# A change to a kernel

A Trainium2 kernel in Tile. Each change is traced through the code before it is run; then its result is given, and at the end why.

## The inputs

From the reference program:

~~~python
D_MODEL = 1024
BATCH = 1
SEQ = 512
DEPTH = 1
DEC_BATCH = 1
DEC_SEQ = 1024
PAST_LEN = 128
D_RNN = D_MODEL
N_LRU_HEADS = 8
LRU_BLOCK = D_RNN // N_LRU_HEADS
LRU_C = 8.0
CONV_A_WIDTH = 4
CONV_A_LEFT = 2
D_FNET = D_MODEL // 2
N_FNET_GROUPS = 4
FNET_GROUP = D_FNET // N_FNET_GROUPS
D_FF = 2816
CONV_F_WIDTH = 3
CONV_F_LEFT = 1
N_MOD = 6
RMS_EPS = 1e-6
D_IN = 2 * D_RNN + D_FNET + 2 * D_MODEL
kernel_name = "hybrid_rglru_fnet_convffn_encoder"
_drawn_inputs = setup_inputs
def setup_inputs(seed: int = 0) -> dict:
    key = jax.random.key(seed)
    ks = jax.random.split(key, 32)
    f32 = jnp.float32
    nrm = lambda k, shape, scale: jax.random.normal(k, shape, f32) * scale
    p = jax.random.uniform(ks[13], (DEPTH, 2, D_RNN), f32, 0.9, 0.999)
    return {
        'x_prompt': nrm(ks[0], (BATCH, SEQ, D_MODEL), 1.0),
        'x_sample': nrm(ks[1], (DEC_BATCH, DEC_SEQ, D_MODEL), 1.0),
        'c_prompt': nrm(ks[2], (BATCH, D_MODEL), 1.0),
        'c_sample': nrm(ks[3], (DEC_BATCH, D_MODEL), 1.0),
        'w_ada': nrm(ks[4], (DEPTH, D_MODEL, N_MOD * D_MODEL), D_MODEL ** -0.5),
        'b_ada': nrm(ks[5], (DEPTH, N_MOD * D_MODEL), 0.02),
        'g_pre_mix': 1.0 + nrm(ks[6], (DEPTH, D_MODEL), 0.02),
        'w_in': nrm(ks[7], (DEPTH, D_MODEL, D_IN), D_MODEL ** -0.5),
        'conv_w': nrm(ks[8], (DEPTH, CONV_A_WIDTH, D_RNN), CONV_A_WIDTH ** -0.5),
        'conv_b': nrm(ks[9], (DEPTH, D_RNN), 0.02),
        'w_lru_a': nrm(ks[10], (DEPTH, 2, N_LRU_HEADS, LRU_BLOCK, LRU_BLOCK), LRU_BLOCK ** -0.5),
        'b_lru_a': nrm(ks[11], (DEPTH, 2, D_RNN), 0.02),
        'w_lru_x': nrm(ks[12], (DEPTH, 2, N_LRU_HEADS, LRU_BLOCK, LRU_BLOCK), LRU_BLOCK ** -0.5),
        'b_lru_x': nrm(ks[14], (DEPTH, 2, D_RNN), 0.02),
        'lru_lambda': jnp.log(p) - jnp.log1p(-p),
        'w_a_out': nrm(ks[15], (DEPTH, D_RNN, D_MODEL), D_RNN ** -0.5),
        'w_b_out': nrm(ks[16], (DEPTH, D_FNET, D_MODEL), D_FNET ** -0.5),
        'w_o': nrm(ks[17], (DEPTH, D_MODEL, D_MODEL), D_MODEL ** -0.5),
        'g_post_mix': 1.0 + nrm(ks[18], (DEPTH, D_MODEL), 0.02),
        'g_pre_ffn': 1.0 + nrm(ks[19], (DEPTH, D_MODEL), 0.02),
        'w_up': nrm(ks[20], (DEPTH, D_MODEL, 2 * D_FF), D_MODEL ** -0.5),
        'ffn_conv_w': nrm(ks[21], (DEPTH, CONV_F_WIDTH, 2 * D_FF), CONV_F_WIDTH ** -0.5),
        'ffn_conv_b': nrm(ks[22], (DEPTH, 2 * D_FF), 0.02),
        'w_down': nrm(ks[23], (DEPTH, D_FF, D_MODEL), D_FF ** -0.5),
        'g_post_ffn': 1.0 + nrm(ks[24], (DEPTH, D_MODEL), 0.02),
    }
def setup_inputs(seed=0):
    import zlib
    import numpy as np
    out = dict(_drawn_inputs(seed))
    spreads = {}
    factors = {'g_pre_mix': 4.285,
     'conv_b': 2.863,
     'b_lru_a': 8.0,
     'b_lru_x': 8.0,
     'g_post_mix': 5.209,
     'g_pre_ffn': 13.772,
     'ffn_conv_b': 16.051,
     'g_post_ffn': 20.907}
    for name, (base, spread) in spreads.items():
        noise = np.random.default_rng([zlib.crc32(name.encode()), seed]).standard_normal(out[name].shape)
        drawn = base * np.exp(spread * noise) if base else spread * noise
        out[name] = __import__('jax').numpy.asarray(drawn.astype(out[name].dtype))
    for name, factor in factors.items():
        out[name] = (out[name] * factor).astype(out[name].dtype)
    return out
~~~

## The kernel

This version passes the check below. Parts that the changes do not touch are left out, as marked.

~~~python
import math
from contextlib import ExitStack
import numpy as np
import concourse.bass as bass
import concourse.tile as tile
from concourse import mybir
from concourse._compat import with_exitstack
F32 = mybir.dt.float32
F32R = mybir.dt.float32r
AF = mybir.ActivationFunctionType
ALU = mybir.AluOpType
PSUM = bass.MemoryType.PSUM
DRAM = bass.MemoryType.DRAM
D = 1024
KT = D // 128
HEADS = 8
# ... lines 17 to 23 stand in the diff
BIG_BUFS = 40
# ... lines 25 to 30 stand in the diff
V_BLRU = 40
V_LAM = 72
V_GPM = 88
V_GOM = 96
V_GPF = 104
V_GOF = 112
V_BADA = 120
V_FW = 168
V_FB = 300
V_C = 344
V_END = 360
class Seq:
    def __init__(self, name, idx, n, x, y):
        self.name, self.idx, self.n, self.x, self.y = name, idx, n, x, y
        self.nf = 1024 // n
# ... lines 46 to 53 stand in the diff
        self.raw = self.hi = self.lo = None
class Step:
    def __init__(self, mm=None, post=None, unit=None, pre=None, loads=()):
        self.mm, self.post, self.unit, self.pre, self.loads = mm, post, unit, pre, loads
class Enc:
    def __init__(self, ctx, tc, a, outs):
        self.tc, self.nc, self.a = tc, tc.nc, a
        self.const = ctx.enter_context(tc.tile_pool(name="const", bufs=1))
        self.sb = ctx.enter_context(tc.tile_pool(name="sb", bufs=1))
        self.psp = ctx.enter_context(tc.tile_pool(name="psp", bufs=4, space=PSUM))
# ... lines 64 to 71 left out
    def nm(self, s):
        self.uid += 1
        return f"{s}{self.uid}"
    def big(self, shape, dtype=F32, name="b"):
        return self.sb.tile(shape, dtype, tag="big", bufs=BIG_BUFS, name=self.nm(name))
    def small(self, cols=1):
        return self.sb.tile([128, cols], F32, tag="small", bufs=32, name=self.nm("sm"))
    def ps(self, shape):
        return self.psp.tile(shape, F32, tag="ps", bufs=4, name=self.nm("ps"))
    def dram(self, shape, name):
        return self.dr.tile(shape, F32, tag=name, name=name)
    def split(self, hi, lo, src, act=False, keep=None):
        nc = self.nc
        if act:
            nc.scalar.activation(out=hi, in_=src, func=AF.Copy)
        else:
            nc.vector.tensor_copy(hi, src)
        nc.vector.tensor_tensor(out=lo, in0=src[:, 0:keep], in1=hi[:, 0:keep].bitcast(F32), op=ALU.subtract)
    def split_all(self, pairs):
        nc = self.nc
        for out, src in pairs:
            nc.scalar.activation(out=out[:, 0, :], in_=src, func=AF.Copy)
        for out, src in pairs:
            nc.vector.tensor_tensor(out=out[:, 1, :], in0=src, in1=out[:, 0, :].bitcast(F32), op=ALU.subtract)
    def load_unit(self, u):
        u.raw = self.sb.tile([128, u.cols], F32, tag="raw", bufs=RAW_BUFS, name=self.nm("raw"))
        self.nc.sync.dma_start(out=u.raw, in_=u.src)
    def prep_unit(self, u):
        hl = self.sb.tile([128, 2, u.cols], F32R, tag="hl", bufs=HL_BUFS, name=self.nm("hl"))
        u.hi, u.lo = hl[:, 0, :], hl[:, 1, :]
        src = u.raw
        if u.mix:
            nc = self.nc
            src = self.big([128, u.cols], name="wb")
            ab = u.raw[:, 0:512].rearrange("p (s c) -> p s c", s=2)
# ... lines 107 to 114 left out
        self.split(u.hi, u.lo, src, act=u.on_act)
    def defer(self, fn, d):
        self.late.append((self.now + d, fn))
    def begin(self, steps):
        self.steps = steps
        self.units = [s for s in steps if s.unit is not None or s.pre is not None]
        self.ld = self.pp = self.rl = 0
# ... lines 122 to 163 left out
    def mmul(self, *args, **kw):
        self.nc.tensor.matmul(*args, **kw)
    def trans(self, *args):
        self.nc.tensor.transpose(*args)
    def passes(self, u, xh, xl):
        return ((u.hi, xh), (u.hi, xl), (u.lo, xh))
    def fm_mm(self, outs, u, col0, xh, xl, first=True, last=True):
        nk = len(xh)
        for k in range(nk):
            for q, (w, x) in enumerate(self.passes(u, xh, xl)):
                for out, cols in outs:
                    self.mmul(
                        out, lhsT=w[:, col0 + k * 128:col0 + (k + 1) * 128], rhs=x[k][:, cols],
                        start=(first and k == 0 and q == 0), stop=(last and k == nk - 1 and q == 2))
    def km_mm(self, outs, lhs, u, nk, ncol, first, last):
        for j in range(nk):
            for o, out in enumerate(outs):
                lh, ll = lhs(j, o)
                w = slice(j * ncol, (j + 1) * ncol)
                for q, (l, r) in enumerate(((lh, u.hi), (lh, u.lo), (ll, u.hi))):
# ... lines 184 to 194 stand in the diff
            u = Unit(table[m], KT * 128, on_act=on_act)
# ... lines 196 to 210 stand in the diff
        self.mhalf = self.const.tile([128, 1], F32, name="mhalf")
        self.halfb = self.const.tile([128, 32], F32, name="halfb")
        self.k2 = self.const.tile([128, 16], F32, name="k2")
        self.nk4 = self.const.tile([128, 16], F32, name="nk4")
        self.mod = self.const.tile([128, 6, 2, 8], F32, name="mod")
        self.gs = self.const.tile([128, 2, 2, 8], F32, name="gs")
        self.gtg = self.const.tile([128, 2, 2, 8], F32, name="gtg")
        self.cact = self.const.tile([128, 8, 16, 2], F32, name="cact")
        nc.sync.dma_start(out=self.vec, in_=a["vec"])
        nc.sync.dma_start(out=self.ident, in_=a["ident"])
    def setup_vec(self):
# ... lines 222 to 225 left out
        odd = self.odd.bitcast(F32).rearrange("p (k o) -> p k o", o=2)
# ... lines 227 to 233 left out
        src = sc.rearrange("p (k o s) -> p k o s", o=1, s=2).to_broadcast([128, 8, 16, 2])
# ... lines 235 to 238 left out
        ab, e, den, s, q, pl = (self.small(16) for _ in range(6))
# ... lines 240 to 254 left out
    def cond_step(self):
        nc = self.nc
        raw = []
        def ld():
            for s in range(2):
                raw.append(self.big([128, 1024], name="c"))
                nc.sync.dma_start(out=raw[s], in_=self.a["c"][s:s + 1, :].to_broadcast([128, 1024]))
        def post():
            for s in range(2):
                t = self.cvec[s] = self.big([128, 1024], name="cs")
                nc.scalar.activation(out=t, in_=raw[s], func=AF.Tanh, scale=0.5)
                nc.vector.scalar_tensor_tensor(out=t, in0=t, scalar=1.0, in1=raw[s], op0=ALU.add, op1=ALU.mult)
            raw.clear()
        return Step(loads=[ld], post=post)
    def ada_steps(self, job):
        nc = self.nc
        box = {}
        def ld(k):
            def f():
                box[k] = self.big([128, 1024], name="ada")
                nc.sync.dma_start(out=box[k], in_=self.a["w_adaT"][job - 2, k])
            return f
        def dot(k, s):
            def f():
                w = box.pop(k) if s else box[k]
                out = w if s else self.big([128, 1024], name="adap")
                nc.vector.scalar_tensor_tensor(
                    out=out, in0=w, scalar=0.5, in1=self.cvec[s], op0=ALU.mult, op1=ALU.mult,
                    accum_out=self.mod[:, job, s, k:k + 1])
            return f
        def out():
            bias = self.vec[:, V_BADA + job * 8:V_BADA + job * 8 + 8]
            sub, kind = divmod(job, 3)
# ... lines 288 to 299 left out
        steps = [Step(loads=[] if s else [ld(k)], post=dot(k, s)) for k in range(8) for s in range(2)]
# ... lines 301 to 306 left out
        ps = self.ps([16, 128])
        self.trans(ps, self.gtg[:, sub].rearrange("p s k -> p (s k)"), self.ident)
        sb = self.sb.tile([16, 128], F32, tag="gaterow", bufs=1, name=self.nm("gr"))
# ... lines 310 to 312 left out
    def gate_steps(self, sq, sub, box):
        def ld():
            box["gate"] = self.big([128, 1024], name="gate")
            src = self.grow[sub].rearrange("(s k) c -> s (k c)", s=2)[sq.idx:sq.idx + 1, :]
            self.nc.sync.dma_start(out=box["gate"], in_=src.to_broadcast([128, 1024]))
        return [Step(post=ld)]
    def fold_loads(self):
        nc = self.nc
        nc.sync.dma_start(out=self.fold, in_=self.a["fold"])
        tiles = []
        for g in range(4):
            tiles.append(self.big([128, 1024], name="wxbt"))
            nc.sync.dma_start(out=tiles[g], in_=self.a["wxbT"][g])
        return tiles
    def fold_in(self, tiles, out, ks):
# ... lines 328 to 345 stand in the diff
        ss = self.small()
        rs = self.small()
        xn = self.big([128, 1024], name="xn")
        nc.scalar.activation(out=xn, in_=x, func=AF.Square, accum_out=ss)
        self.rstd(rs, ss)
        def scale():
            if later:
                nc.scalar.activation(out=xn, in_=x, func=AF.Copy, scale=rs[:, 0:1])
            else:
                nc.vector.tensor_scalar(out=xn, in0=x, scalar1=rs[:, 0:1], scalar2=None, op0=ALU.mult)
        if later:
            self.defer(scale, 1)
        else:
            scale()
# ... lines 360 to 365 left out
    def h_steps(self, sq, src, sub, box, quads=False):
# ... lines 367 to 369 left out
        rows = []
        def ld(t):
            def f():
                x = self.big([128, 1024], name="x")
                nc.sync.dma_start(out=x, in_=src[t * 128:(t + 1) * 128, :])
                rows.append(x)
            return f
        def norm(t):
            return lambda: xn.append(self.norm_rows(rows[t], True))
        def tr(g):
            def f():
                ps = self.ps([128, sq.nf, sq.n])
                for i in range(sq.nf):
                    k = g * sq.nf + i
                    for t in range(sq.tt):
# ... lines 385 to 412 stand in the diff
                    self.split(t[:, 0, :], t[:, 1, :], h[:, 0, c * 512:(c + 1) * 512])
                    box.setdefault((g // 4, c), []).append(t)
            return f
        a = [Step(loads=[ld(t)], post=norm(t)) for t in range(sq.tt)]
        b = [Step(mm=tr(g)) for g in range(sq.groups)]
        return a, b
    def lead_in(self, sq, src, jobs, hb, sizes):
        nc, a = self.nc, self.a
        hb["hi"], hb["lo"] = [], []
        x, xn, ada, w, ps, tr, sb = [], [], {}, {}, {}, {}, {}
        parts = [(sum(sizes[:i]), nk) for i, nk in enumerate(sizes)]
        def load(q):
            k0, nk = parts[q]
            cols = slice(k0 * 128, (k0 + nk) * 128)
# ... lines 427 to 437 left out
        def split_w(q, j, wait=False):
            cols = sq.nf * parts[q][1] * 128
# ... lines 440 to 449 left out
        def ada_mm(q):
# ... lines 451 to 455 left out
            tiles = ada.pop(q)
# ... lines 457 to 466 left out
        def ada_out(q):
            k0, nk = parts[q]
# ... lines 469 to 471 left out
            rows = sb.pop(q)
# ... lines 473 to 487 left out
        def turn(q, i):
            k0, nk = parts[q]
# ... lines 490 to 495 left out
        def modulate(q, i, then=None):
            k0, nk = parts[q]
            nk = min(2, nk - i)
            h = self.big([128, nk, 512], name="h")
            hi = self.big([128, nk, 512], F32R, name="hh")
            lo = self.big([128, nk, 512], F32R, name="hl")
            t = tr.pop((q, i))
            for f in range(nk):
                k = k0 + i + f
                nc.scalar.activation(
                    out=h[:, f, :], in_=t[:, f, :], func=AF.Identity,
                    scale=self.gs[:, 0, sq.idx, k:k + 1], bias=self.mod[:, 0, sq.idx, k:k + 1])
            for f in range(nk):
                self.split(hi[:, f, :], lo[:, f, :], h[:, f, :])
                hb["hi"].append(hi[:, f, :])
# ... lines 511 to 516 stand in the diff
            nc.sync.dma_start(out=x[t], in_=src[t * 128:(t + 1) * 128, :])
        load(0)
        self.setup_vec()
        load(1)
        wxf = []
        for t in range(4):
            xn.append(self.norm_rows(x[t], False))
# ... lines 524 to 533 left out
        for q, (k0, nk) in enumerate(parts):
# ... lines 535 to 562 left out
    def conv_a(self, sq, ps, g, box):
# ... lines 564 to 566 left out
        for f in range(sq.nf):
            m = g * sq.nf + f
            w = self.vec[:, V_CONVW + 4 * m:V_CONVW + 4 * m + 4]
            nc.scalar.activation(
                out=xc[:, f, :], in_=ps[:, f, :], func=AF.Identity, scale=w[:, 2:3],
                bias=self.vec[:, V_CONVB + m:V_CONVB + m + 1])
# ... lines 573 to 580 left out
        hi = self.big([128, sq.nf, n], F32R, name="xch")
        lo = self.big([128, sq.nf, n], F32R, name="xcl")
        self.split(hi, lo, xc)
        box[g] = (xc, hi, lo)
    def lru_step(self, sq, g, box, hs):
        nc = self.nc
        n, nf = sq.n, sq.nf
        cols = nf * 512
        u = Unit(self.a["w_lru_" + sq.name][g], cols)
        th = {}
        def mm():
            xc, hi, lo = box[g]
            for d in range(2):
                for ty in range(2):
# ... lines 595 to 599 left out
                    for f in range(nf):
                        b = (d * 2 + ty) * 8 + g * nf + f
                        nc.scalar.activation(out=t[:, f, :], in_=ps[:, f, :], func=AF.Tanh, scale=0.5,
                                             bias=self.halfb[:, b:b + 1])
                    th[d, ty] = t
            for d in range(2):
                r = th[d, 0]
                ea = self.big([128, nf, n], name="ea")
                for f in range(nf):
                    k = d * 8 + g * nf + f
                    nc.scalar.activation(out=ea[:, f, :], in_=r[:, f, :], func=AF.Exp,
                                         scale=self.nk4[:, k:k + 1], bias=self.nk4[:, k:k + 1])
                    nc.scalar.activation(out=r[:, f, :], in_=r[:, f, :], func=AF.Tanh,
                                         scale=self.k2[:, k:k + 1], bias=self.k2[:, k:k + 1])
# ... lines 614 to 626 left out
        def s3():
# ... lines 628 to 640 left out
            box.pop(g)
        def post():
            self.defer(s1, 0)
            self.defer(s2, 1)
            self.defer(s3, 1)
        return Step(mm=mm, post=post, unit=u)
    def spill_post(self, dst):
        def post(ps):
            t = self.big(list(ps.shape), name="sg")
            self.nc.scalar.activation(out=t, in_=ps, func=AF.Tanh, scale=0.5)
            self.defer(lambda: self.nc.sync.dma_start(out=dst, in_=t.rearrange("p f n -> p (f n)")), 1)
        return post
    def mix_heads(self, sq, hb, hs, sig, lead=0):
        xh, xl = (lambda: hb["hi"]), (lambda: hb["lo"])
        xc = {}
# ... lines 656 to 662 stand in the diff
            jobs.append(("w_xa", g, lambda ps, g=g: self.conv_a(sq, ps, g, xc)))
            jobs.append(fill.pop(0))
            if g:
                jobs += [g - 1, fill.pop(0)]
        jobs += fill[:1] + [sq.groups - 1] + fill[1:]
        steps = []
        for j in jobs[lead:]:
            if isinstance(j, int):
                steps.append(self.lru_step(sq, j, xc, hs))
# ... lines 672 to 674 left out
    def ya_steps(self, sq, hb, hs, yb):
        nc = self.nc
        steps = []
        yb["hi"], yb["lo"] = [], []
        def post(ps, g):
            gl = self.big([128, sq.nf, sq.n], name="gl")
            nc.scalar.activation(out=gl, in_=ps, func=AF.Gelu_apprx_tanh)
            nc.vector.scalar_tensor_tensor(out=gl, in0=hs[g], scalar=0.5, in1=gl, op0=ALU.mult, op1=ALU.mult)
            hs.pop(g)
            hi = self.big([128, sq.nf, sq.n], F32R, name="yh")
            lo = self.big([128, sq.nf, sq.n], F32R, name="yl")
            self.split(hi, lo, gl, act=True)
            for f in range(sq.nf):
                yb["hi"].append(hi[:, f, :])
                yb["lo"].append(lo[:, f, :])
# ... lines 690 to 780 stand in the diff
                        for o in range(2):
                            z[name, o] = self.big([128, 2, nch * HALF], F32R, name="z")
                        if len(cols) == 3:
                            z["edge"] = self.big([96, nch * HALF], F32R, name="ze")
                    at = slice(c * HALF, (c + 1) * HALF)
                    if len(cols) == 3:
# ... lines 787 to 793 stand in the diff
                steps.append(Step(mm=mm, unit=u, post=post))
        steps[-1].post, last = None, steps[-1].post
        def done():
            last()
            pq.clear()
        steps[-1].post = done
        return steps
    def merge_steps(self, sq, yb, z, sig, mg):
        nc = self.nc
        n, nf = sq.n, sq.nf
        nch = n // 512
        mid = n // 2
        steps = []
        for g in range(sq.groups):
            box = {}
            def ld(w, g=g, box=box):
                def f():
                    box[w] = self.big([128, nf, n], name="sg")
                    nc.sync.dma_start(out=box[w].rearrange("p f n -> p (f n)"), in_=sig[w, g])
                return f
            def mm_b(u, f, box=box):
                if f == 0:
                    box["u"], box["v"] = self.ps([128, 2, 512]), self.ps([128, 2, 512])
                for key, name, c0 in (("u", "cos", 0), ("v", "sin", 256)):
                    outs = []
                    for c in range(nch):
# ... lines 820 to 828 stand in the diff
                            self.mmul(out, lhsT=u.hi[0:96, 512:640], rhs=z["edge"][:, cols], start=False, stop=True)
            def join(g=g, box=box):
                if "m" in box and "y" in box:
                    m = mg[g] = box.pop("m")
                    nc.vector.tensor_tensor(out=m, in0=m, in1=box.pop("y"), op=ALU.add)
            def post_b(box=box, join=join):
                vs = self.big([128, 2, HALF], name="vs")
                y = self.big([128, nf, n], name="yb")
                uu, vv = box.pop("u"), box.pop("v")
                nc.scalar.activation(out=vs, in_=vv[:, :, 0:HALF], func=AF.Copy)
                if nf == 1:
                    nc.vector.tensor_tensor(
                        out=y[:, 0, 0:2 * HALF].rearrange("p (b c) -> p b c", b=2), in0=uu[:, :, 0:HALF], in1=vs,
                        op=ALU.add)
                    for b, lo, hi in ((0, 1, HALF), (1, HALF, mid)):
# ... lines 844 to 878 left out
    def rows_steps(self, sq, table, act, gate, src, dst, last=False, fsrc=None):
        nc = self.nc
        nku = table.shape[1]
        steps = []
        for t0 in range(0, sq.tt, 4):
# ... lines 884 to 899 left out
                    def mm(u=u, ku=ku, hold=hold, box=box):
                        if ku == 0:
                            box["ps"] = [self.ps([128, 2, 512]) for _ in range(2)]
                        outs = [box["ps"][o // 2][:, o % 2, :] for o in range(4)]
                        hi, lo = hold.pop("x")
                        def lhs(j, o):
                            return hi[:, j, o * 128:(o + 1) * 128], lo[:, j, o * 128:(o + 1) * 128]
                        self.km_mm(outs, lhs, u, 2, 512, ku == 0, ku == nku - 1)
# ... lines 908 to 910 left out
                            def f():
                                act[k] = self.big([128, 1, 1024], name="fq")
                                nc.sync.dma_start(out=act[k][:, 0, :], in_=fsrc[k])
# ... lines 914 to 917 left out
                            def f():
                                xres[o] = self.big([128, 1024], name="xr")
                                nc.sync.dma_start(out=xres[o], in_=src[(t0 + o) * 128:(t0 + o + 1) * 128, :])
# ... lines 921 to 950 left out
                    def post(half=half, evict=evict, finish=finish):
                        evict((0, 1))
                        evict((2, 3))
                        if half == 1:
                            for o in range(4):
                                self.defer(finish(o), o // 2 + 1)
# ... lines 957 to 964 left out
                                        def lhs(j, _):
                                            sl = slice(o * 128, (o + 1) * 128)
                                            return hi[:, j, sl], lo[:, j, sl]
# ... lines 968 to 978 left out
        steps = []
# ... lines 980 to 1000 left out
                def f():
                    for key in keys:
                        x = self.big([128, 2, 512], F32R, name="hx")
                        self.split(x[:, 0, :], x[:, 1, :], box[key], act=True)
                        hb.setdefault(key, []).append(x)
                return f
            def both(join=join, sums=sums):
                join()
                sums()
# ... lines 1010 to 1013 left out
        steps = []
        table = self.a["w_up"]
# ... lines 1016 to 1018 left out
                def f():
                    box[key] = self.big([128, 1024], name="cf")
                    nc.scalar.activation(
                        out=box[key], in_=c, func=AF.Identity, scale=self.vec[:, V_FW + 3 * m + 1:V_FW + 3 * m + 2],
                        bias=self.vec[:, V_FB + m:V_FB + m + 1])
                return f
            def tap(c, m, key, t):
                def f():
                    o, i = (slice(1, 1024), slice(0, 1023)) if t == 0 else (slice(0, 1023), slice(1, 1024))
                    nc.vector.scalar_tensor_tensor(
                        out=box[key][:, o], in0=c[:, i], scalar=self.vec[:, V_FW + 3 * m + t:V_FW + 3 * m + t + 1],
                        in1=box[key][:, o], op0=ALU.mult, op1=ALU.add)
# ... lines 1031 to 1043 left out
                ps = box["ps"] = self.ps([128, 1, 1024])
# ... lines 1045 to 1102 left out
            def mm(i, x, ps, half, b=b, w=w):
                def f():
                    if i in (0, 2):
                        b[ps] = self.ps([128, 2, 512])
                    hi, lo = w.pop(i)
                    for j in range(KT // 2):
                        for q, (l, r) in enumerate(((hi, 0), (hi, 1), (lo, 0))):
                            self.mmul(
                                b[ps][:, half, :], lhsT=l[:, j * 128:(j + 1) * 128], rhs=hb[x][j][:, r, :],
                                start=(i < 4 and j == 0 and q == 0), stop=(i in (1, 4, 5, 6) and j == KT // 2 - 1 and q == 2), skip_group_check=True)
                return f
# ... lines 1114 to 1168 left out
    def up_steps(self, sq, hb, fo):
        nc = self.nc
        steps = []
        xh, xl = (lambda: hb["hi"]), (lambda: hb["lo"])
        for g in range(FT // sq.nf):
# ... lines 1174 to 1182 left out
            steps += self.fm_steps(sq, self.a["w_up"], range(FT + g * sq.nf, FT + (g + 1) * sq.nf), xh, xl, post_g,
                                   on_act=True)
            steps += self.fm_steps(sq, self.a["w_up"], range(g * sq.nf, (g + 1) * sq.nf), xh, xl, post_v,
                                   on_act=True)
# ... lines 1187 to 1200 left out
def place(main, side, at):
    out = []
    side = list(side)
    at = sorted(at)
# ... lines 1205 to 1211 left out
def encoder(ctx: ExitStack, tc: tile.TileContext, a, outs):
    nc = tc.nc
    e = Enc(ctx, tc, a, outs)
    p, s = e.p, e.s
    x2 = {q.name: e.dram([q.n, D], "x2" + q.name) for q in (p, s)}
    sig = {q.name: {(w, g): e.dram([128, 1024], f"sg{q.name}{w}{g}") for w in range(2) for g in range(q.groups)}
           for q in (p, s)}
    with tc.manual_schedule():
        e.setup()
        h1 = {"p": {}, "s": {}}
        h2 = {"p": {}, "s": {}}
        hs = {q: {} for q in "ps"}
        yb = {q: {} for q in "ps"}
        pq = {q: {} for q in "ps"}
        z = {q: {} for q in "ps"}
        mg = {q: {} for q in "ps"}
        gate = {(q, i): {} for q in "ps" for i in range(2)}
# ... lines 1229 to 1235 stand in the diff
        first, heads = e.mix_heads(p, h1["p"], hs["p"], sig["p"], lead=3)
        side = [e.cond_step()] + e.ada_steps(2) + [Step(), Step()] + e.gate_steps(p, 0, gate["p", 0])
        steps = mix(p, heads)
        ya = len(steps) - 10
        sa, sbt = e.h_steps(s, a["x_sample"], 0, h1["s"])
        steps += weave(e.merge_steps(p, yb["p"], z["p"], sig["p"], mg["p"]), sa, 1, 1)
        steps = place(steps, side, [ya - 10] + [ya + i // 2 for i in range(16)] + [ya + 10] + [ya + 22] * 9)
        steps += weave(e.rows_steps(p, a["w_o"], mg["p"], gate["p", 0], a["x_prompt"], x2["p"]), sbt, 0, 1)
        _, heads = e.mix_heads(s, h1["s"], hs["s"], sig["s"])
        steps += place(mix(s, heads), e.ada_steps(3) + e.ada_steps(4), [*range(28), *range(36, 46)])
# ... lines 1246 to 1249 left out
        steps += weave(e.up_steps(p, h2["p"], fo["p"]),
                       e.ada_steps(5) + [Step()] * 2 + e.gate_steps(p, 1, gate["p", 1]), 2, 1)
        sa, sbt = e.h_steps(s, x2["s"], 1, h2["s"], quads=True)
        steps += weave(e.rows_steps(p, a["w_down"], fo["p"], gate["p", 1], x2["p"], outs[0]),
                       sa + sbt, 0, 1)
        fs = e.dram([FT, 128, 1024], "fs")
        steps += place(e.up_quads(s, h2["s"], fs, 3), e.quad_sums(h2["s"]), [0, 1, 2, 2, 3, 3, 4, 4])
        steps += weave(e.rows_steps(s, a["w_down"], fo["s"], gate["s", 1], x2["s"], outs[1], last=True, fsrc=fs),
                       e.gate_steps(s, 1, gate["s", 1]), 4, 1)
        e.begin(steps)
        e.lead_in(p, a["x_prompt"], first, h1["p"], (2, 2, 2, 2))
        e.emit()
# ... lines 1262 to 1268 stand in the diff
    out = []
# ... lines 1270 to 1289 stand in the diff
    return np.ascontiguousarray(w.reshape(k // 128, 128, m // 128, 128).transpose(2, 1, 0, 3)).reshape(m // 128, 128, k)
def _km(w):
    k = w.shape[0]
    v = w.reshape(k // 256, 2, 128, 2, 512).transpose(3, 0, 2, 1, 4)
    return np.ascontiguousarray(v).reshape(2, k // 256, 128, 1024)
def _cols(v):
    return np.ascontiguousarray(v).reshape(-1, 128).T
def layouts(i):
    f = {k: np.asarray(v) for k, v in i.items()}
# ... lines 1299 to 1301 left out
    o["wxbT"] = np.ascontiguousarray(wi[:, 2048:2560].T).reshape(4, 128, 1024)
    o["w_ga"], o["w_gb"] = _fm(wi[:, 2560:3584]), _fm(wi[:, 3584:4608])
    o["w_up"] = _fm(f["w_up"][0])
    o["w_a"] = _fm(f["w_a_out"][0])
    o["w_o"] = _km(f["w_o"][0])
    o["w_down"] = _km(f["w_down"][0])
    lru = np.stack([f["w_lru_a"][0], f["w_lru_x"][0]], 1).transpose(2, 3, 0, 1, 4).reshape(HEADS, 128, 512)
    o["w_lru_s"] = np.ascontiguousarray(lru)
# ... lines 1310 to 1321 stand in the diff
    o["w_adaT"] = np.ascontiguousarray(f["w_ada"][0][:, 2048:].T).reshape(4, 8, 128, 1024)
    o["c"] = np.concatenate([f["c_prompt"], f["c_sample"]])
    c = np.stack([f["c_prompt"][0], f["c_sample"][0]], -1).reshape(8, 128, 2).transpose(1, 0, 2).reshape(128, 16)
    parts = [
        f["conv_w"][0].reshape(4, 8, 128).transpose(2, 1, 0).reshape(128, 32),
        _cols(f["conv_b"][0]),
        np.stack([f["b_lru_a"][0], f["b_lru_x"][0]], 1).reshape(32, 128).T,
        f["lru_lambda"][0].reshape(16, 128).T,
        _cols(f["g_pre_mix"][0]), _cols(f["g_post_mix"][0]), _cols(f["g_pre_ffn"][0]), _cols(f["g_post_ffn"][0]),
        f["b_ada"][0].reshape(48, 128).T,
        f["ffn_conv_w"][0].reshape(3, 44, 128).transpose(2, 1, 0).reshape(128, 132),
        f["ffn_conv_b"][0].reshape(44, 128).T,
        c,
    ]
    o["vec"] = np.ascontiguousarray(np.concatenate(parts, 1))
# ... lines 1337 to 1341 left out
def kernel(**inputs):
# ... lines 1343 to 1349 left out
    outs = [nc.dram_tensor(f"out_{i}_dram", (n, D), F32, kind="ExternalOutput").ap() for i, n in enumerate((512, 1024))]
# ... lines 1351 to 1355 left out
~~~

## The check

Each version is built for the chip and then run in the instruction-level simulator with its race detector on. The run must end, and the outputs must be finite and agree with the reference within bounds. A version can fail by a data race, a semaphore race, a deadlock, NaN or inf, wrong values, a read of memory that it has not written, or a refusal by the build. The simulator fills memory that was never written with NaN and refuses most reads of bytes that still belong to an earlier tile. Tile gives a tile its slot at its first write; tiles of one tag take their slots in the order in which the code first writes them, while other ready work may be reordered; a deadlock over slots is found when the kernel is built.

## Change 1, to the kernel above

~~~diff
--- before.py
+++ after.py
@@ -17,7 +17,8 @@
 DFF = 2816
 FT = DFF // 128
 GRP = 4
-NPQ = 516
+NPQ = 512
+NCOS = 260
 HALF = 258
 WIDE = 1032
 EPS = 1e-6
@@ -25,6 +26,7 @@
 RAW_BUFS = 3
 HL_BUFS = 4
 AHEAD = 3
+PAIR_AHEAD = 2
 LOAD_AHEAD = 5
 V_CONVW = 0
 V_CONVB = 32
@@ -46,8 +48,7 @@
         self.tt = n // 128
         self.chunks = n // 512
         self.groups = KT // self.nf
-        self.mirror = n == 1024
-        self.pq_tiles = self.tt // 2 if self.mirror else self.tt
+        self.pq_tiles = self.tt // 2
 class Unit:
     def __init__(self, src, cols, mix=False, on_act=False, whole=True):
         self.src, self.cols, self.mix, self.on_act, self.whole = src, cols, mix, on_act, whole
@@ -184,11 +185,10 @@
                     self.mmul(
                         out, lhsT=l, rhs=r[:, w],
                         start=(first and j == 0 and q == 0), stop=(last and j == nk - 1 and q == 2))
-    def fm_chunks(self, sq, ps, f, mirror=False):
-        n = sq.n
-        cols = [slice(0, 512), slice(n, n // 2, -1) if mirror else slice(512, 1024)]
-        return [(ps[:, f, c * 512:(c + 1) * 512], cols[c]) for c in range(sq.chunks)]
-    def fm_steps(self, sq, table, tiles, xh, xl, post, on_act=False, mirror=False):
+    def fm_chunks(self, sq, ps, f):
+        cols = [slice(c * 512, (c + 1) * 512) for c in range(sq.chunks)]
+        return [(ps[:, f, c], c) for c in cols]
+    def fm_steps(self, sq, table, tiles, xh, xl, post, on_act=False):
         box = {}
         steps = []
         for f, m in enumerate(tiles):
@@ -196,15 +196,16 @@
             def mm(u=u, f=f):
                 if f == 0:
                     box["ps"] = self.ps([128, sq.nf, sq.n])
-                self.fm_mm(self.fm_chunks(sq, box["ps"], f, mirror), u, 0, xh(), xl())
+                self.fm_mm(self.fm_chunks(sq, box["ps"], f), u, 0, xh(), xl())
             steps.append(Step(mm=mm, unit=u))
         steps[-1].post = lambda: post(box.pop("ps"))
         return steps
     def setup(self):
         nc, a = self.nc, self.a
+        self.hrow = {q.name: self.dram([KT, 128, q.n], "hrow" + q.name) for q in (self.p, self.s)}
         self.wxb = self.dram([KT, 128, NPQ], "wxb")
         self.ident = self.const.tile([128, 128], F32, name="ident")
-        self.fold = self.const.tile([128, 130], F32, name="fold")
+        self.fold = self.const.tile([128, 128], F32, name="fold")
         self.vec = self.const.tile([128, V_END], F32, name="vec")
         self.ones = self.const.tile([128, 128], F32, name="ones")
         self.odd = self.const.tile([1, HALF], F32R, name="odd")
@@ -328,18 +329,17 @@
         nc = self.nc
         for k in ks:
             ps = self.ps([128, 2, 512])
-            v = ps[:, :, 0:260].rearrange("p h (g c) -> p h g c", g=2)
+            v = ps[:, 0, :].rearrange("p (g c) -> p g c", g=4)
             for g in range(4):
                 self.mmul(
-                    v[:, g // 2, g % 2, :], lhsT=tiles[g][:, k * 128:(k + 1) * 128], rhs=self.fold,
+                    v[:, g, :], lhsT=tiles[g][:, k * 128:(k + 1) * 128], rhs=self.fold,
                     start=True, stop=True)
             w = self.big([128, NPQ], name="wxf")
             nc.scalar.activation(
-                out=w[:, 0:256].rearrange("p (h g c) -> p h g c", h=2, g=2), in_=v[:, :, :, 0:64], func=AF.Copy)
+                out=w[:, 0:252].rearrange("p (g c) -> p g c", g=4), in_=v[:, :, 0:63], func=AF.Copy)
             nc.scalar.activation(
-                out=w[:, 260:516].rearrange("p (h g c) -> p h g c", h=2, g=2), in_=v[:, :, :, 64:128], func=AF.Copy)
-            nc.vector.tensor_copy(
-                w[:, 256:260].rearrange("p (h g c) -> p h g c", h=2, g=2), v[:, :, :, 128:129])
+                out=w[:, 260:512].rearrange("p (g c) -> p g c", g=4), in_=v[:, :, 65:128], func=AF.Copy)
+            nc.vector.tensor_copy(w[:, 252:260].rearrange("p (a g) -> p g a", a=2), v[:, :, 63:65])
             out.append(w)
     def norm_rows(self, x, later):
         nc = self.nc
@@ -385,28 +385,24 @@
                         self.trans(
                             ps[:, i, t * 128:(t + 1) * 128], xn[t][:, k * 128:(k + 1) * 128], self.ident)
                 n = sq.n
-                mirror = sq.mirror and sub == 0
-                w = n + 2 if mirror else n
-                h = self.big([128, sq.nf, w], name="h")
-                parts = [(slice(0, 512), slice(0, 512)), (slice(513, 1025), slice(1023, 511, -1))]
+                h = self.big([128, sq.nf, n], name="h")
                 for i in range(sq.nf):
                     k = g * sq.nf + i
-                    for o, src in parts if mirror else [(slice(0, n), slice(0, n))]:
-                        nc.scalar.activation(
-                            out=h[:, i, o], in_=ps[:, i, src], func=AF.Identity,
-                            scale=self.gs[:, sub, sq.idx, k:k + 1], bias=self.mod[:, 3 * sub, sq.idx, k:k + 1])
-                if mirror:
-                    nc.vector.tensor_copy(h[:, 0, 512:513], h[:, 0, 1024:1025])
-                    w = n + 1
+                    nc.scalar.activation(
+                        out=h[:, i, 0:n], in_=ps[:, i, :], func=AF.Identity,
+                        scale=self.gs[:, sub, sq.idx, k:k + 1], bias=self.mod[:, 3 * sub, sq.idx, k:k + 1])
                 if quads:
                     blocks(h)
                     return
-                hi = self.big([128, sq.nf, n + 2 if mirror else n], F32R, name="hh")
-                lo = self.big([128, sq.nf, n + 2 if mirror else n], F32R, name="hl")
-                self.split(hi[:, :, 0:w], lo[:, :, 0:w], h[:, :, 0:w])
+                hi = self.big([128, sq.nf, n], F32R, name="hh")
+                lo = self.big([128, sq.nf, n], F32R, name="hl")
+                self.split(hi, lo, h)
                 for i in range(sq.nf):
                     box["hi"].append(hi[:, i, :])
                     box["lo"].append(lo[:, i, :])
+                if sub == 0:
+                    self.defer(lambda: nc.sync.dma_start(
+                        out=self.hrow[sq.name][g * sq.nf:(g + 1) * sq.nf].rearrange("k p n -> p k n"), in_=h), 1)
             def blocks(h):
                 for c in range(2):
                     t = self.big([128, 2, 512], F32R, name="hx")
@@ -511,6 +507,8 @@
                 hb["lo"].append(lo[:, f, :])
                 if f == 0 and then is not None:
                     then()
+            nc.sync.dma_start(
+                out=self.hrow[sq.name][k0 + i:k0 + i + nk].rearrange("k p n -> p k n"), in_=h)
         taps = self.fold_loads()
         for t in range(4):
             x.append(self.big([128, 1024], name="x"))
@@ -656,7 +654,7 @@
         def tiles(g):
             return range(g * sq.nf, (g + 1) * sq.nf)
         def proj(nm, g, post):
-            return self.fm_steps(sq, self.a[nm], tiles(g), xh, xl, post, on_act=sq.nf == 1, mirror=sq.mirror)
+            return self.fm_steps(sq, self.a[nm], tiles(g), xh, xl, post, on_act=sq.nf == 1)
         fill = [(nm, g, self.spill_post(sig[w, g])) for g in range(sq.groups) for w, nm in enumerate(("w_ga", "w_gb"))]
         jobs = []
         for g in range(sq.groups):
@@ -690,91 +688,112 @@
         for g in range(sq.groups):
             tiles = range(g * sq.nf, (g + 1) * sq.nf)
             steps += self.fm_steps(sq, self.a["w_ya"], tiles, lambda: hb["hi"], lambda: hb["lo"],
-                                   lambda ps, g=g: post(ps, g), on_act=True, mirror=sq.mirror)
+                                   lambda ps, g=g: post(ps, g), on_act=True)
         steps[-1].post, last = None, steps[-1].post
         def done():
             last()
             hb.clear()
         steps[-1].post = done
         return steps
-    def pq_steps(self, sq, hb, pq):
+    def pair_up(self, sq, h, eo):
+        nc = self.nc
+        n, m = sq.n, sq.n // 2
+        for x in h:
+            nc.vector.tensor_copy(x[:, :, n:n + 1], x[:, :, m:m + 1])
+            t = self.big([128, sq.nf, 2, m], name="eo")
+            back = x[:, :, n:m:-1]
+            nc.vector.tensor_tensor(out=t[:, :, 0, :], in0=x[:, :, 0:m], in1=back, op=ALU.add)
+            nc.vector.tensor_tensor(out=t[:, :, 1, :], in0=x[:, :, 0:m], in1=back, op=ALU.subtract)
+            hi = self.big([128, sq.nf, 2, m], F32R, name="eh")
+            lo = self.big([128, sq.nf, 2, m], F32R, name="el")
+            self.split(hi, lo, t, act=True)
+            eo += [(hi[:, i], lo[:, i]) for i in range(sq.nf)]
+    @staticmethod
+    def both(a, b):
+        def f():
+            if a is not None:
+                a()
+            b()
+        return f
+    def pq_steps(self, sq, pq, before):
         nc = self.nc
         steps = []
-        n = sq.n
-        row = {}
-        per = 2 if sq.mirror else 4
-        for t0 in range(0, sq.pq_tiles, per):
-            for half in range(2):
-                box = {}
-                for k0 in range(0, KT, 4):
-                    src = self.wxb[k0:k0 + 4, :, half * HALF:(half + 1) * HALF].rearrange("k p c -> p k c")
-                    u = Unit(src, 4 * HALF)
-                    def mm(u=u, k0=k0, t0=t0, box=box):
-                        if k0 == 0:
-                            box["ps"] = [self.ps([128, 2, 512]) for _ in range(2)]
-                        outs = [box["ps"][o // 2][:, o % 2, 0:HALF] for o in range(4)]
-                        def lhs(j, o):
-                            a = (t0 + o // 2) * 128 + o % 2 * (n // 2) if sq.mirror else (t0 + o) * 128
-                            return [hb[w][k0 + j][:, a:a + 128] for w in ("hi", "lo")]
-                        self.km_mm(outs, lhs, u, 4, HALF, k0 == 0, k0 == KT - 4)
-                    def post(t0=t0, half=half, box=box):
-                        for t in range(t0, t0 + per):
-                            if half == 0:
-                                pq[t] = self.big([128, 2, NPQ], F32R, name="pq")
-                        cols = slice(half * HALF, (half + 1) * HALF)
-                        if not sq.mirror:
-                            self.split_all([(pq[t0 + i][:, :, cols], box["ps"][i // 2][:, i % 2, 0:HALF])
-                                            for i in range(per)])
-                            return
-                        for i in range(per):
-                            t = t0 + i
-                            q = pq[t][:, :, cols]
-                            ps = box["ps"][i]
-                            a, b = ps[:, 0, 0:HALF], self.big([128, HALF], name="pb")
-                            e = self.big([128, HALF], name="pe")
-                            nc.scalar.activation(out=b, in_=ps[:, 1, 0:HALF], func=AF.Copy)
-                            np_ = HALF if half == 0 else 4 * 64 + 4 - HALF
-                            if t == 0:
-                                if half == 0:
-                                    row["f"] = self.big([1, 260], name="row")
-                                nc.vector.tensor_tensor(
-                                    out=row["f"][:, half * HALF:half * HALF + np_], in0=a[0:1, 0:np_],
-                                    in1=b[0:1, 0:np_], op=ALU.subtract)
-                            nc.vector.tensor_tensor(out=e[:, 0:np_], in0=a[:, 0:np_], in1=b[:, 0:np_], op=ALU.add)
-                            if np_ < HALF:
-                                nc.vector.tensor_tensor(
-                                    out=e[:, np_:], in0=a[:, np_:], in1=b[:, np_:], op=ALU.subtract)
-                            self.split(q[:, 0, :], q[:, 1, :], e, act=True)
-                        if sq.mirror and t0 == 0 and half == 1:
-                            r = row.pop("f")
-                            pq["row"] = self.big([1, 2, 260], F32R, name="rowhl")
-                            nc.vector.tensor_scalar(
-                                out=r, in0=r, scalar1=0.5 / math.sqrt(n), scalar2=None, op0=ALU.mult)
-                            self.split(pq["row"][:, 0, :], pq["row"][:, 1, :], r)
-                    steps.append(Step(mm=mm, unit=u, post=post if k0 else None))
+        n, nt = sq.n, sq.pq_tiles
+        box, eo = {}, []
+        parts = (slice(0, NCOS), slice(NCOS, NPQ))
+        rows = {}
+        def ld(j):
+            def f():
+                rows[j] = []
+                for i in range(2 // sq.nf):
+                    k = 2 * j + i
+                    x = self.big([128, sq.nf, n + 2], name="hr")
+                    nc.sync.dma_start(
+                        out=x[:, :, 0:n], in_=self.hrow[sq.name][k:k + sq.nf].rearrange("k p n -> p k n"))
+                    rows[j].append(x)
+            return f
+        def pair(j):
+            return lambda: self.pair_up(sq, rows.pop(j), eo)
+        for j in range(KT // 2):
+            u = Unit(self.wxb[2 * j:2 * j + 2].rearrange("k p c -> p k c"), 2 * NPQ, on_act=True)
+            def mm(u=u, j=j):
+                if j == 0:
+                    box["ps"] = [self.ps([128, 2, 512]) for _ in range(nt // 2 + 1)]
+                    box["out"] = [box["ps"][t // 2][:, t % 2, :] for t in range(nt)]
+                    box["row"] = box["ps"][-1][0:1, 0, 0:NCOS]
+                for i in range(2):
+                    k = 2 * j + i
+                    hi, lo = eo.pop(0)
+                    wh, wl = u.hi[:, i * NPQ:(i + 1) * NPQ], u.lo[:, i * NPQ:(i + 1) * NPQ]
+                    end = k == KT - 1
+                    for t in range(nt):
+                        for c, cols in enumerate(parts):
+                            x = slice(t * 128, (t + 1) * 128)
+                            for q, (l, r) in enumerate(((hi, wh), (hi, wl), (lo, wh))):
+                                self.mmul(
+                                    box["out"][t][:, cols], lhsT=l[:, c, x], rhs=r[:, cols],
+                                    start=(k == 0 and c == 0 and q == 0), stop=(end and c == 1 and q == 2),
+                                    skip_group_check=True)
+                    for q, (l, r) in enumerate(((hi, wh), (hi, wl), (lo, wh))):
+                        self.mmul(box["row"], lhsT=l[:, 1, 0:1], rhs=r[:, 0:NCOS],
+                                  start=(k == 0 and q == 0), stop=(end and q == 2))
+            def post():
+                for t in range(nt):
+                    pq[t] = self.big([128, 2, NPQ], F32R, name="pq")
+                self.split_all([(pq[t], box["out"][t]) for t in range(nt)])
+                r = self.big([1, NCOS], name="row")
+                nc.scalar.activation(out=r, in_=box["row"], func=AF.Copy, scale=0.5 / math.sqrt(n))
+                pq["row"] = self.big([1, 2, NCOS], F32R, name="rowhl")
+                self.split(pq["row"][:, 0, :], pq["row"][:, 1, :], r)
+                box.clear()
+            steps.append(Step(mm=mm, unit=u, post=post if j == KT // 2 - 1 else None))
+        for j in range(KT // 2):
+            st = (before + steps)[len(before) - PAIR_AHEAD + j]
+            st.loads = list(st.loads) + [ld(j)]
+            st.post = self.both(st.post, pair(j))
         return steps
     def dft_steps(self, sq, pq, z):
         nc = self.nc
         steps = []
         nch = sq.n // 512
         nk = sq.pq_tiles
-        parts = (("cos", (0, 128, 132)), ("sin", (260, 388)))
+        parts = (("cos", ((0, 128), (128, 256), (132, 260))), ("sin", ((260, 388), (388, 512))))
         for c in range(nch):
             for name, cols in parts:
                 box = {}
                 u = Unit(self.a[f"{name}_{sq.name}"][c], nk * HALF)
                 def mm(u=u, name=name, cols=cols, box=box):
                     box["ps"] = [self.ps([128, 2, 512]) for _ in range((len(cols) + 1) // 2)]
-                    outs = [box["ps"][o // 2][:, o % 2, 0:HALF] for o in range(len(cols))]
+                    outs = [box["ps"][o // 2][0:b - a, o % 2, 0:HALF] for o, (a, b) in enumerate(cols)]
                     def lhs(j, o):
-                        q = pq[j][:, :, cols[o]:cols[o] + 128]
+                        q = pq[j][:, :, cols[o][0]:cols[o][1]]
                         return q[:, 0, :], q[:, 1, :]
-                    edge = sq.mirror and name == "cos"
+                    edge = name == "cos"
                     self.km_mm(outs, lhs, u, nk, HALF, True, not edge)
                     if edge:
                         for o, out in enumerate(outs):
                             for w in range(2):
-                                self.mmul(out, lhsT=pq["row"][:, w, cols[o]:cols[o] + 128], rhs=self.odd,
+                                self.mmul(out, lhsT=pq["row"][:, w, cols[o][0]:cols[o][1]], rhs=self.odd,
                                           start=False, stop=w == 1)
                 def post(c=c, name=name, cols=cols, box=box):
                     if c == 0:
@@ -787,7 +806,8 @@
                         e = box["ps"][1][96:128, 0, 0:HALF]
                         for r in (0, 64):
                             nc.scalar.activation(out=z["edge"][r:r + 32, at], in_=e, func=AF.Copy)
-                    self.split_all([(z[name, o][:, :, at], box["ps"][0][:, o, 0:HALF]) for o in range(2)])
+                    rows = [slice(0, b - a) for a, b in cols]
+                    self.split_all([(z[name, o][rows[o], :, at], box["ps"][0][rows[o], o, 0:HALF]) for o in range(2)])
                     if len(cols) == 3:
                         nc.vector.tensor_tensor(
                             out=z["edge"][32:64, at], in0=e, in1=z["edge"][0:32, at].bitcast(F32), op=ALU.subtract)
@@ -820,9 +840,10 @@
                         outs.append((box[key][:, f + c, 0:HALF], slice(c * HALF, (c + 1) * HALF)))
                     for k in range(2):
                         x = z[name, k]
+                        rows = slice(0, 124 if key == "v" and k else 128)
                         for q, (w, x) in enumerate(self.passes(u, x[:, 0, :], x[:, 1, :])):
                             for out, cols in outs:
-                                self.mmul(out, lhsT=w[:, c0 + k * 128:c0 + (k + 1) * 128], rhs=x[:, cols],
+                                self.mmul(out, lhsT=w[rows, c0 + k * 128:c0 + (k + 1) * 128], rhs=x[rows, cols],
                                           start=(k == 0 and q == 0), stop=(key == "v" and k == 1 and q == 2))
                     if key == "u":
                         for out, cols in outs:
@@ -1229,7 +1250,7 @@
         fo = {q: {} for q in "ps"}
         def mix(q, heads):
             out = heads
-            out += e.pq_steps(q, h1[q.name], pq[q.name])
+            out += e.pq_steps(q, pq[q.name], heads)
             out += e.ya_steps(q, h1[q.name], hs[q.name], yb[q.name])
             out += e.dft_steps(q, pq[q.name], z[q.name])
             return out
@@ -1262,7 +1283,7 @@
         e.flush()
 def _dft(n):
     k = np.arange(n // 2 + 1)
-    rows = n // 2 if n == 1024 else n
+    rows = n // 2
     m = np.arange(rows)
     ang = 2.0 * np.pi * ((m[:, None] * k[None, :]) % n) / n
     nch = n // 512
@@ -1270,20 +1291,19 @@
     for fn in (np.cos, np.sin):
         w = np.zeros((rows, nch * HALF))
         w[:, :n // 2 + 1] = fn(ang)
-        if fn is np.cos and rows < n:
+        if fn is np.cos:
             w[0, 1::2] = 0.0
         w = (w * (0.5 / math.sqrt(n))).reshape(rows // 128, 128, nch, HALF).transpose(2, 1, 0, 3)
         out.append(np.ascontiguousarray(w.astype(np.float32)).reshape(nch, 128, rows // 128 * HALF))
     return out
 def _fold():
     g = D // 2 // GRP
-    j = np.arange(g)[:, None]
-    c = np.arange(g // 2)[None, :]
-    ang = 2.0 * np.pi * ((j * c) % g) / g
-    m = np.zeros((g, 130))
-    m[:, 0:64] = np.cos(ang)
-    m[:, 64:128] = np.sin(ang)
-    m[:, 128] = np.where(np.arange(g) % 2 == 0, 1.0, -1.0)
+    ang = 2.0 * np.pi * (np.outer(np.arange(g), np.arange(1, g // 2)) % g) / g
+    m = np.zeros((g, 128))
+    m[:, 0:63] = np.cos(ang)
+    m[:, 63] = 1.0
+    m[:, 64] = np.where(np.arange(g) % 2 == 0, 1.0, -1.0)
+    m[:, 65:128] = np.sin(ang)
     return (m / math.sqrt(g)).astype(np.float32)
 def _fm(w):
     k, m = w.shape
@@ -1310,12 +1330,14 @@
     o["w_lru_p"] = np.ascontiguousarray(lru.reshape(4, 2, 128, 512).transpose(0, 2, 1, 3)).reshape(4, 128, 1024)
     wb = f["w_b_out"][0].reshape(GRP, 128, D)
     ab = np.zeros((5, 128, D), np.float32)
+    two = np.zeros((2, 256, D), np.float32)
     for g in range(GRP):
-        r = slice(64 * (g % 2), 64 * (g % 2) + 64)
-        ab[g // 2, r] = wb[g, 0:64]
-        ab[2 + g // 2, r][1:] = wb[g, 127:64:-1]
+        r = slice(63 * g, 63 * g + 63)
+        two[0, r], two[1, r] = wb[g, 1:64], wb[g, 127:64:-1]
+        two[0, 252 + g] = wb[g, 0]
         for r in (0, 32, 64):
             ab[4, r + 28 + g] = wb[g, 64]
+    ab[0:4] = two.reshape(4, 128, D)
     o["w_b"] = np.ascontiguousarray(ab.reshape(5, 128, 8, 128).transpose(2, 1, 0, 3)).reshape(8, 128, 640)
     wa = f["w_ada"][0].reshape(8, 128, 6, 1024)
     o["w_ada"] = np.ascontiguousarray(wa[:, :, 0:2].transpose(2, 0, 1, 3))
~~~

### Trace

1. The diff, hunk by hunk.
- Constants: `NPQ` goes 516 to 512; `NCOS = 260` and `PAIR_AHEAD = 2` are new.
- `Seq`: `mirror` is gone; `pq_tiles` is 2 for p and 4 for s.
- `fm_chunks`/`fm_steps`: natural column order.
- `setup`: DRAM `hrow`; `fold` has 128 columns.
- `fold_in`: four groups in one PSUM bank, new column layout.
- `h_steps`/`modulate`: h unmirrored, written to `hrow`.
- `pair_up`/`pq_steps`: loads h back ("hr"), forms even and odd halves ("eo", "eh", "el", tag big), nt banks plus a row bank, loads and posts hung on earlier steps.
- `dft_steps`, `merge_steps`, `_dft`, `_fold`, `layouts`: 124-row sin block, new weight order.

2. Fold layout. The copies fill `w[:, 0:252]`, `252:260` and `260:512`, so all 512 columns are written. Column 252+g is the constant and 256+g the alternating sum. In `layouts`, `two[0, 252 + g] = wb[g, 0]` meets 252+g. The edge rows 96..127 of output 132..260 are columns 228..259, so 256+g falls on 28+g, which is `ab[4, r + 28 + g]`. The sin block has 252 rows, 128 and 124; `rows = slice(0, 124 ...)` limits the last read to the rows `split_all` wrote. This closes.

3. Pairing algebra. `x[:, :, n:n + 1]` receives `x[m]`, and `back = x[:, :, n:m:-1]` gives n, n-1, ..., m+1, which is m elements. E[0] = h0+h[m] and O[0] = h0-h[m]. `w[0, 1::2] = 0.0` drops E[0] for odd k, and the row `lhsT=l[:, 1, 0:1]` supplies O[0] through `odd`, scaled by 0.5/sqrt(n). sin of row 0 is zero. Values are right for both n.

4. PSUM flags. In one bank, c=0 writes 0:260 with start at k=0, then c=1 writes 260:512 without start. The Trainium skill's PSUM page says `first_mm` clears the bits of the whole 2 KiB bank, so the odd block's first write overwrites and later ones add. Start comes once per bank and always first. The row has its own bank. s takes `nt // 2 + 1` = 3 of 4 `ps` slots, p takes 2. This closes.

5. DRAM order. `hrow` for p is written in `lead_in`, and for s one step after each `tr(g)`, both before the head steps whose last members carry the read. `k0 + i + nk` uses the reduced `nk`, matching h's shape. The names agree. Tile tracks these accesses.

6. Indexing of hooks. `before` is `heads` before extension. j=0,1 land on `before[-2]` and `before[-1]`; j=2,3 land on `steps[0]` and `steps[1]`. `eo.pop(0)` twice per step takes what pair j appended: two entries for p from one tile, two for s from two tiles. No pop from an empty list.

7. Slot size of tag big. "hr" for p is 2*514 = 1028 floats, and z for s stays at 1032, so a slot does not grow. The question left is the number of slots: do 40 suffice for s?

8. Order of the last s heads. nf=1 gives 8 `w_xa`, 16 fills and 8 lru jobs, 32 steps. Steps 30 and 31 are a fill and lru 7, so `pair(0)` is in step 30's post and `pair(1)` in lru 7's post, before the first pq matmul has read anything.

9. Tiles still to be read when lru 7's post runs:
- `h1["s"]` hi and lo: 8 groups times 2 = 16, read until `ya_steps`.
- `hs`: groups 0..6 = 7, read in `ya_steps`.
- `cvec`: 2, read by `ada_steps(5)` later.
- lru 7: xc 1 (its hi and lo have had their last matmul), `th` 4, `ea` 2 = 7, for the deferred `s1`, `s2`, `s3`.
- eo of pair 0: two hi and two lo = 4, read first by pq step 0.
Without the `sg` of step 30, whose deferred store is still to come, the sum is 36.

10. `both(a, b)` calls `a()`, which only defers s1..s3, then `pair(1)` at once. Its two hr tiles make 38. First x: t 39, x dead 38, hi 39, lo 40, t dead 39. Second x: t 40, x dead 39, hi 40, and lo needs a 41st slot, because `split` reads t and hi in the instruction that writes lo. No slot is free; the eo tiles wait for pq matmuls coming later, and the lru tiles for deferred work, whose left-out lines may hold first writes that come later in the tag's order.

11. Read-ahead only adds to this. The loads of pairs 2 and 3 sit at steps 32 and 33; if `emit` issues step loads two or more steps early, four more hr tiles are held, about 45. The lines of `emit` (122 to 163) and part of the lru body (614 to 640) are left out, so the exact excess is not fixed. A body that retires one or two of the seven lru tiles early would fit only without any read-ahead.

12. Is the method of counting sound against the unchanged phase? In `ya_steps`, at group 6: hb 16, yb 12, hs 2, pq 4, row 1, cvec 2 = 37; gl 38, one hs dead 37, hi 38, lo 39. That fits in 40 with one to spare, so the pool is already close to full in this sequence and the count is plausible. The old pq phase held hb 16, hs 8, cvec 2, pq up to 4 and a few short-lived tiles, with no eo and no hr.

13. The p sequence. hb is 8 tiles and hs 4, so the same pairing stays far below 40. It closes for p.

14. Operands. pair_up's two inputs start on the same partition; the row's ScalarE read is one partition of PSUM into SBUF; DMA touches only SBUF and DRAM. An M=1 float32r stationary is unusual, and the Trainium skill does not say that it is refused.

15. Weighing. Arithmetic, flags and ordering hold. The fault that stands is the big tag for s: eo and hr of two pairs, alive beside lru 7's working set, 16 h tiles, 7 hs and 2 cvec, ask for at least a 41st slot on the printed count. The forecast is a deadlock over slots found at the build, with the left-out emission and lru lines as the reserve for a pass.

Verdict before the run: it deadlocks (chance of passing: 36 in 100).

### Result

The version deadlocked.

~~~text
DeadlockException: Deadlock detected!
Tile raw781_5095 (needed by I-5096, InstDMACopy from kernel.py::99) is waiting for a slot of tag 'raw' of pool 'sb' (bufs=3); all of that tag's slots are held by raw750_4902, raw760_4975, raw769_5041.
Tile th777_5071 (needed by I-5078, InstActivation from kernel.py::600) is waiting for a slot of tag 'big' of pool 'sb' (bufs=40); all of that tag's slots are held by ada733_4784, cs224_1432, cs225_1435, hh476_2862, hh486_2913, hh494_2962, hh502_3011, hh522_3084, hh534_3139, hh541_3186, hh547_3231, hl477_2863, hl487_2914, hl495_2963, hl503_3012, hl523_3085, hl535_3140, hl542_3187, hl548_3232, hr751_4906, hr752_4908, hr757_4968, hr758_4970, hr762_4979, hr763_4981, hr766_5034, hr767_5036, th586_3552, th616_3799, th646_4046, th675_4293, th705_4540, th735_4787, th771_5044, th773_5053, th775_5062, x [cut]
Tile ps798_5242 (needed by I-5244, InstMatmult from kernel.py::166) is waiting for a slot of tag 'ps' of pool 'psp' (bufs=4); all of that tag's slots are held by ps776_5070, ps782_5097, ps786_5160, ps796_5233.
If the tiles on a line above must be live at the same time, raise bufs= for their tag or give some of them another tag.
  line 1373, in kernel: with tile.TileContext(nc) as tc:
~~~

## Trying a fix

The `big` line of the message shows `th777` without a slot. Steps 8 to 11 of the trace found this shortage, but it strikes earlier: `hr751` to `hr767` are all four pairs' eight rows, read ahead by `LOAD_AHEAD = 5` beside 16 `hh`/`hl`, two `cs`, `ada733`, six older `th` and `th771`, `th773`, `th775`; the rest is cut.

~~~diff
--- before.py
+++ after.py
@@ -27,5 +27,5 @@
 HL_BUFS = 4
 AHEAD = 3
-PAIR_AHEAD = 2
+PAIR_AHEAD = 1
 LOAD_AHEAD = 5
 V_CONVW = 0
@@ -734,5 +734,8 @@
             return f
         def pair(j):
-            return lambda: self.pair_up(sq, rows.pop(j), eo)
+            def f():
+                ld(j)()
+                self.pair_up(sq, rows.pop(j), eo)
+            return f
         for j in range(KT // 2):
             u = Unit(self.wxb[2 * j:2 * j + 2].rearrange("k p c -> p k c"), 2 * NPQ, on_act=True)
@@ -770,6 +773,5 @@
         for j in range(KT // 2):
             st = (before + steps)[len(before) - PAIR_AHEAD + j]
-            st.loads = list(st.loads) + [ld(j)]
-            st.post = self.both(st.post, pair(j))
+            st.mm = self.both(st.mm, pair(j))
         return steps
     def dft_steps(self, sq, pq, z):
@@ -1264,5 +1266,5 @@
         steps += weave(e.rows_steps(p, a["w_o"], mg["p"], gate["p", 0], a["x_prompt"], x2["p"]), sbt, 0, 1)
         _, heads = e.mix_heads(s, h1["s"], hs["s"], sig["s"])
-        steps += place(mix(s, heads), e.ada_steps(3) + e.ada_steps(4), [*range(28), *range(36, 46)])
+        steps += place(mix(s, heads), e.ada_steps(3) + e.ada_steps(4), [*range(28), *range(34, 44)])
         pa, pbt = e.h_steps(p, x2["p"], 1, h2["p"])
         steps += weave(e.merge_steps(s, yb["s"], z["s"], sig["s"], mg["s"]),
~~~

Each pair is now loaded and formed one step ahead, after that step's matmuls. At lru 7: 16 `h1`, 7 `hs`, 2 `cvec`, one `ada`, 7 lru tiles make 33; a pending `sg` and the pair's peak of five give 39. Pair 1 peaks likewise, its predecessor being read. Since pq shrank from eight steps to four, side work moves two steps earlier to spare `ya_steps`, whose last group likely fills all 40. The risks are left-out emission lines and a fault hidden behind this one. Chance of passing: 69 in 100.

The patched version passed the check.

The run confirms that the slot deadlock is gone in the check; the patched version was not run on a chip. The patch cures the fault by holding one pair's `hr` tiles at a time. It gives up the early loads and `PAIR_AHEAD = 2`. "Steps 8 to 11 of the trace found this shortage" is too broad: only step 11 names the read-ahead. The counts and the `place` edit guess at left-out lines; that edit is unproven alone.

## Why change 1 failed

Slots of one tag go out in the order of first writes, as the check's text says. The consumers `pair(j)` begin with new `big` tiles of their own, behind the lru step that stalls, so the loaded rows cannot be released before it goes on. Before the change the pq steps loaded no `big` tiles; their matmuls read the resident `hb` tiles. With all eight `hr` tiles read ahead, no slot is left for `th777`, and the build fails.

On a chip. The build stops while the instructions are being ordered, so no program exists and nothing reaches a chip.

The trace in hindsight. The outcome was reached mainly by a wrong cause. Step 10 decided it, placing the stall in lru 7's post; the message shows it earlier, likely at lru 6.

Step 10, "lo needs a 41st slot": a count of 41 in code order is not yet a deadlock. The matmuls of pq step 0 read pair 0's `eh` and `el` and write only PSUM. They need no new `big` slot, so they can run while `lo` waits, and release those four tiles. That the deferred lru work has "first writes" later in the tag's order rests on left-out lines.

Step 15, "The fault that stands", repeats this. Step 11, "Read-ahead only adds to this", ranks the real cause as an extra; eight hr tiles were held, not the six that steps 10 and 11 come to, and at an earlier step. It rested on the left-out `emit`, though `LOAD_AHEAD = 5` is printed.

Step 9's sum leaves out ada tiles, though one was held at the stall.

To carry over. When a change puts new tile loads into a step's load list that is run ahead, count the tag's slots from the step that many places earlier up to the consumer, with all the loaded tiles alive. It deadlocks where a first write of the tag finds no slot and every held tile can be released only by work that stands behind that write.
